# A change to a kernel

A Trainium2 kernel in Tile. Each change is traced through the code before it is run; then its result is given, and at the end why.

## The inputs

From the reference program:

~~~python
D_MODEL = 1024
BATCH = 1
SEQ = 512
DEPTH = 1
D_CONV = 1024
CONV_K = 31
D_RNN = 1280
LRU_HEADS = 16
LRU_BLOCK = D_RNN // LRU_HEADS
LRU_CONV_K = 4
LRU_C = 8.0
D_FF = ((int(math.ceil(8 * D_MODEL / 3)) + 255) // 256) * 256
IN_SPLITS = (2 * D_CONV, D_RNN, D_RNN, D_MODEL, D_MODEL)
D_IN = sum(IN_SPLITS)
EPS = 1e-6
kernel_name = "hybrid_conformer_conv_rglru_gated_block"
_drawn_inputs = setup_inputs
def setup_inputs(seed: int = 0) -> dict:
    key = jax.random.key(seed)
    ks = jax.random.split(key, 32)
    f32 = jnp.float32
    L = DEPTH
    def nrm(k, shape, fan_in, scale=1.0):
        return jax.random.normal(k, shape, f32) * (scale * fan_in ** -0.5)
    def small(k, shape, s=0.02):
        return jax.random.normal(k, shape, f32) * s
    x = jax.random.normal(ks[0], (BATCH, SEQ, D_MODEL), f32)
    a0 = jax.random.uniform(ks[16], (L, D_RNN), f32, 0.9, 0.999)
    lru_lambda = jnp.log(a0) - jnp.log1p(-a0)
    return {
        "x": x,
        "norm1_g": 1.0 + small(ks[1], (L, D_MODEL)),
        "w_in": nrm(ks[2], (L, D_MODEL, D_IN), D_MODEL),
        "b_in": small(ks[3], (L, D_IN)),
        "conv_dw_w": nrm(ks[4], (L, CONV_K, D_CONV), CONV_K),
        "conv_dw_b": small(ks[5], (L, D_CONV)),
        "conv_ln_g": 1.0 + small(ks[6], (L, D_CONV)),
        "conv_ln_b": small(ks[7], (L, D_CONV)),
        "conv_w_out": nrm(ks[8], (L, D_CONV, D_MODEL), D_CONV),
        "conv_b_out": small(ks[9], (L, D_MODEL)),
        "lru_conv_w": nrm(ks[10], (L, LRU_CONV_K, D_RNN), LRU_CONV_K),
        "lru_conv_b": small(ks[11], (L, D_RNN)),
        "lru_wa": nrm(ks[12], (L, LRU_HEADS, LRU_BLOCK, LRU_BLOCK), LRU_BLOCK),
        "lru_ba": small(ks[13], (L, D_RNN)),
        "lru_wx": nrm(ks[14], (L, LRU_HEADS, LRU_BLOCK, LRU_BLOCK), LRU_BLOCK),
        "lru_bx": small(ks[15], (L, D_RNN)),
        "lru_lambda": lru_lambda,
        "lru_w_out": nrm(ks[17], (L, D_RNN, D_MODEL), D_RNN),
        "w_mix_out": nrm(ks[18], (L, D_MODEL, D_MODEL), D_MODEL),
        "norm2_g": 1.0 + small(ks[19], (L, D_MODEL)),
        "ffn_w1": nrm(ks[20], (L, D_MODEL, D_FF), D_MODEL),
        "ffn_w3": nrm(ks[21], (L, D_MODEL, D_FF), D_MODEL),
        "ffn_w2": nrm(ks[22], (L, D_FF, D_MODEL), D_FF),
        "norm_f_g": 1.0 + small(ks[23], (D_MODEL,)),
    }
def setup_inputs(seed=0):
    import zlib
    import numpy as np
    out = dict(_drawn_inputs(seed))
    spreads = {}
    factors = {'norm1_g': 5.179,
     'b_in': 2.971,
     'conv_dw_b': 16.362,
     'conv_ln_g': 40.078,
     'conv_ln_b': 42.212,
     'conv_b_out': 30.379,
     'lru_conv_b': 11.073,
     'lru_ba': 41.321,
     'lru_bx': 35.742,
     'norm2_g': 16.303,
     'norm_f_g': 24.489}
    for name, (base, spread) in spreads.items():
        noise = np.random.default_rng([zlib.crc32(name.encode()), seed]).standard_normal(out[name].shape)
        drawn = base * np.exp(spread * noise) if base else spread * noise
        out[name] = __import__('jax').numpy.asarray(drawn.astype(out[name].dtype))
    for name, factor in factors.items():
        out[name] = (out[name] * factor).astype(out[name].dtype)
    return out
~~~

## The kernel

This version passes the check below. Parts that the changes do not touch are left out, as marked.

~~~python
from contextlib import ExitStack, nullcontext
import concourse.bass as bass
import concourse.tile as tile
from concourse import mybir
from concourse.masks import make_identity
from concourse._compat import with_exitstack
F32 = mybir.dt.float32
F32R = mybir.dt.float32r
AF = mybir.ActivationFunctionType
ALU = mybir.AluOpType
P = 128
T = 512
# ... lines 13 to 16 left out
KC = 31
KL = 4
EPS = 1e-6
LRU_C = 8.0
NH, HB = 16, 80
NT = T // P
ND = D // P
NR = DR // P
NF = DF // P
SLOTS, SHORT = 61, 5
RAW = 8
HL = 5
AHEAD = 4
WARM, WARM_LATER = 13, 5
PACK = HB // 2
ROWS_G = HB + PACK
MEAN_LAG, LAG = 9, 7
LANE_IN, LANE_OUT, XB_LAG, STEP_ROOM, LOAD_AHEAD, GATE_LAG = 3, 0, 1, 8.3, 2, 2
PIECES = 3
SEVEN = (1, 2, 3, 4, 5, 6, 7, 8, 9, 10)
BEGUN, BEGUN_LATER = (1, 2), (3,)
STORED = BEGUN + BEGUN_LATER
OUT_SUMS_OF = 2
SUMS_AT, SUMS_STEP, SUMS_LAG, STORE_LAG = 3, 5, 2, 2
STORED_LAG = 3
SUMS_OWN = 40
MIX_LATE_LAG, LATE_LAG = 2, 8
KEPT = {2: 1, 3: 2, 4: 3, 5: 4, 6: 5, 7: 6, 8: 7, 9: 7, 10: 7}
ROWS = [
    ("norm1_g", 8), ("b_in", 52), ("conv_dw_b", 8), ("conv_ln_g", 8), ("conv_ln_b", 8),
    ("conv_b_out", 8), ("lru_conv_b", 10),
    ("lru_lambda", 10), ("norm2_g", 8), ("lru_conv_w", 40),
    ("conv_dw_w", 248),
]
def head_rows(h):
    c0, c1, out = HB * h, HB * h + HB, []
    while c0 < c1:
        n = min(c1, P * (c0 // P + 1)) - c0
        out.append((c0 // P, c0 % P, c0 - HB * h, n))
# ... lines 56 to 58 left out
def tile_block(ctx, tc, a, out):
# ... lines 60 to 62 left out
    raws = pool("raws", RAW)
    hls = pool("hls", HL)
    psum = pool("psum", 6, space=bass.MemoryType.PSUM)
    psum2 = pool("psum2", 2, space=bass.MemoryType.PSUM)
    def tiles(tag, bufs):
        p_ = pool(tag, bufs)
        return lambda name, dtype=F32: p_.tile([P, T], dtype, tag=tag, name=name)
    longt, shortt = tiles("long", SLOTS), tiles("short", SHORT)
    def pairt(name, dtype=F32R):
        return longt(f"{name}h", dtype), longt(f"{name}l", dtype)
    def bank(name):
        return psum.tile([P, T], F32, tag="mm", name=name)
    def bank2(name):
        return psum2.tile([P, T], F32, tag="cv", name=name)
    vec, act, pe, pool_e = nc.vector, nc.scalar, nc.tensor, nc.gpsimd
    add = lambda o, x, y: vec.tensor_tensor(out=o, in0=x, in1=y, op=ALU.add)
    plus_on = lambda eng, o, x, y: eng.tensor_tensor(out=o, in0=x, in1=y, op=ALU.add)
    newest = {}
    put_off = []
    SYNC = mybir.DependencyInfo(mybir.DependencyClass.Sync, mybir.DependencyReason.DATA)
    def sub(eng, o, x, y):
        return eng.tensor_tensor(out=o, in0=x, in1=y, op=ALU.subtract)
    def split_to(h, l, full, eng, copy=act.copy):
        copy(h, full)
        if eng is None:
            put_off.append((l, full, h.bitcast(F32)))
            return h, l
        last = sub(eng, l, full, h.bitcast(F32))
        newest["sub" if eng is pool_e else "low"] = last.ins
        return h, l
    def first_parts(h, l, full):
        for cs in (slice(0, T), slice(T, 2 * T)):
            (pool_e.tensor_copy if cs.start else act.copy)(h[:, cs], full[:, cs])
            newest["sub"] = sub(pool_e, l[:, cs], full[:, cs], h[:, cs].bitcast(F32)).ins
        return h, l
    def copy_halves(h, full):
        act.copy(h[:, :T], full[:, :T])
        act.copy(h[:, T:], full[:, T:])
    def lows_put_off(behind):
        while put_off:
            with tc.issue_after(behind):
                sub(vec, *put_off.pop(0))
    def split(name, full, eng, p_=None, copy=act.copy):
        p_ = p_ or pairt(name)
        return split_to(*p_, full, eng, copy)
    chunks = []
    held = {}
    emitted = [0]
    loaded_raw = {}
    def wchunk(key, src, kt, cols, where="hl", lo=pool_e, after=None):
        chunks.append((key, src, kt, cols, where, lo, after))
    def load_chunk(i):
        key, src, kt, cols, where = chunks[i][:5]
        if callable(where):
            loaded_raw[i] = where()
            return
        raw = raws.tile([P, 1024], F32, tag="raw", name=f"raw_{key}")
        if i == 0:
            for k in range(0, kt, 4):
                nc.sync.dma_start(raw[:, k * cols : (k + 4) * cols].rearrange("p (k n) -> p k n", k=4), src[:, k : k + 4, :])
        elif callable(src):
            src(raw)
        else:
            newest["load"] = newest["any"] = nc.sync.dma_start(raw[:, : kt * cols].rearrange("p (k n) -> p k n", k=kt), src).ins
        loaded_raw[i] = raw
    def emit_chunk():
        key, src, kt, cols, where, lo, after = chunks[emitted[0]]
        if emitted[0] not in loaded_raw:
            load_chunk(emitted[0])
        raw = loaded_raw.pop(emitted[0])
        emitted[0] += 1
        n = kt * cols
        rv = raw[:, :n]
        if where == "gate":
            hl = hls.tile([P, 2, 1024], F32R, tag="hl", name=f"hl_{key}")
            h = hl[:, 0, :n]
            after(rv, h)
            held[key] = h
        elif where == "hl" or callable(where):
            hl = hls.tile([P, 2, 1024], F32R, tag="hl", name=f"hl_{key}")
            if emitted[0] == 1:
                h, l = first_parts(hl[:, 0, :n], hl[:, 1, :n], rv)
            else:
                h, l = split_to(hl[:, 0, :n], hl[:, 1, :n], rv, lo, act.copy if emitted[0] > 2 else copy_halves)
            held[key] = (h.rearrange("p (k n) -> p k n", k=kt), l.rearrange("p (k n) -> p k n", k=kt))
            if after:
                after()
        else:
            held[key] = [
                split_to(longt(f"{key}h{i}", F32R), longt(f"{key}l{i}", F32R), rv[:, i * T : (i + 1) * T], lo)
                for i in range(2)
            ]
    def emit_to(n):
        while emitted[0] < min(len(chunks), n):
            emit_chunk()
    def weights(key, ahead=AHEAD):
        i = next(i for i, c in enumerate(chunks) if c[0] == key)
        emit_to(i + 1 + ahead)
        newest["at"] = i
        return held.pop(key)
    w_in = a["w_in"][0].rearrange("(k p) n -> p k n", p=P)
    def w_in_chunk(m):
        wchunk(f"in{m}", w_in[:, :, m * P : (m + 1) * P], ND, P, lo=vec if len(chunks) == 1 else pool_e)
    GLU, RX, RG, GA, GB = 0, 16, 26, 36, 44
    gate_view = lambda v: v.rearrange("p (g e m n) -> p g e m n", g=2, e=2, m=2)
    def gate_chunk(q):
        def load(raw):
            v = gate_view(raw[:, :640])
            for g, name in enumerate(("lru_wa", "lru_wx")):
                w = a[name][0, 2 * q : 2 * q + 2]
                nc.sync.dma_start(v[PACK:ROWS_G, g, :, 0, :], w.rearrange("h r c -> r h c"))
                nc.sync.dma_start(v[:PACK, g].rearrange("p e m n -> p (e m) n"), w.rearrange("h (m r) c -> r (h m) c", m=2))
        def below(rv, h):
            x, y_ = (gate_view(v)[:ROWS_G] for v in (rv, h))
            act.copy(y_[:, :, :, 0, :], x[:, :, :, 0, :])
            sub(pool_e, y_[:, :, :, 1, :], x[:, :, :, 0, :], y_[:, :, :, 0, :].bitcast(F32))
            newest["sub"] = pool_e.tensor_copy(y_[:PACK, :, :, 1, :], x[:PACK, :, :, 1, :]).ins
        wchunk(f"gate{q}", load, 1, 640, where="gate", after=below)
    ORDER = """u0 u1 rx0 rx1 gb0 rx2 u2 gb1 h0 rx3 h1 h2 u3 rx4 h3 u4 h4 gb2 h5 rx5 h6 rg0 rx6 h7 u5 rx7 h8 gb3 rg1 rg2 rx8 h9 h10 rg3 gb4 u6 h11 rx9 h12 u7 h13 gb5 rg4 rg5 rg6 ga0 gb6 h14 ga1 gb7 ga2 rg7 h15 ga3 rg8 ga4 ga5 rg9 ga6 ga7""".split()
    ORDER = [(t.rstrip("0123456789"), int(t.lstrip("abcdefghijklmnopqrstuvwxyz"))) for t in ORDER]
    for kind, j in ORDER:
        if kind == "h":
            if j % 2 == 0:
                gate_chunk(j // 2)
        elif kind == "u":
            w_in_chunk(GLU + j)
            w_in_chunk(GLU + 8 + j)
        elif kind not in ("r", "g"):
            w_in_chunk({"rx": RX, "rg": RG, "gb": GB, "ga": GA}[kind] + j)
    lru_out = a["lru_w_out"][0].rearrange("(k p) n -> p k n", p=P)
    for j in range(8):
        for hf in range(2):
            wchunk(f"lo{j}_{hf}", lru_out[:, 5 * hf : 5 * hf + 5, j * P : (j + 1) * P], 5, P)
    conv_out = a["conv_w_out"][0].rearrange("(k p) n -> p k n", p=P)
    for j in [0, 4, 1, 5, 2, 6, 3, 7]:
        wchunk(f"co{j}", conv_out[:, :, j * P : (j + 1) * P], ND, P, lo=vec)
    dram = ctx.enter_context(tc.tile_pool(name="dram", bufs=1, space=bass.MemoryType.DRAM))
    IN_PLACE = ("t2", "t1", "t4", "t3")
    class Quartered:
        def __init__(self, name, w, kh, lo, parts=(), step=None, on_pool=(), put_off=()):
            self.name, self.w, self.kh = name, w, kh
            self.step = step or 1
            self.tile = lambda k, i: k + kh * i if self.step == 1 else 2 * k + i
            self.parts = {n: [None] * kh for n in parts}
            self.all_sums = {n: dram.tile([P, kh, T], F32, tag=f"{name}{n}", name=f"{name}{n}") for n in IN_PLACE if n not in parts}
            self.sums = {(n, k): v[:, k, :] for n, v in self.all_sums.items() for k in range(kh)}
            self.at = {}
            def quarter(n, k):
                if n[0] == "t":
                    assert self is mixq or out_made
                    return self.sums[n, k]
                i, h = int(n[1]) - 1, int(n[2]) - 1
                return w[:, self.tile(k, i), h * T : (h + 1) * T]
            def chunk(key, of):
                def load(raw_t):
                    for i, q in enumerate(of):
                        nc.sync.dma_start(raw_t[:, i * T : (i + 1) * T], quarter(*q))
                for i, q in enumerate(of):
                    self.at[q] = (f"{name}{key}", i)
                wchunk(f"{name}{key}", load, len(of), T, lo=None if key in put_off else pool_e if key in on_pool else lo)
            for p_ in (("b11", "t1", "b21"), ("t2", "t3", "b22"), ("t4",)):
                p_ = [n for n in p_ if n not in parts]
                for k in range(kh):
                    if len(p_) % 2 and k % 2 == 0:
                        chunk(f"{p_[-1]}_{k}", [(p_[-1], i) for i in (k, k + 1) if i < kh])
                    if len(p_) > 1:
                        chunk(f"{p_[0]}_{k}", [(n, k) for n in p_[:2]])
        def order(self):
            return [self.tile(k, i) for k in range(self.kh) for i in range(2)]
        def get(self, k, *names, ahead=AHEAD):
            out = []
            for n in names:
                if n in self.parts:
                    out.append(self.parts[n][k])
                    continue
                key, i = self.at[n, k]
                if key not in self.loaded:
                    self.loaded[key] = weights(key, ahead)
                h, l = self.loaded[key]
                out.append((h[:, i, :], l[:, i, :]))
            return out
        loaded = {}
        def make_sums(self, k):
            q = [raws.tile([P, 1024], F32, tag="raw", name=f"{self.name}ws{k}_{i}") for i in range(2)]
            for i, v in enumerate(q):
                nc.sync.dma_start(v, self.w[:, self.tile(k, i), :])
            (q11, q12), (q21, q22) = ((v[:, :T], v[:, T:]) for v in q)
            add(q22, q22, q12)
            add(q12, q12, q11)
            add(q11, q22, q11)
            add(q21, q21, q11)
            for n, v in (("t1", q12), ("t2", q11), ("t3", q22), ("t4", q21)):
                if n in self.parts:
                    self.parts[n][k] = split(f"{self.name}{n}{k}", v, vec)
                else:
                    nc.sync.dma_start(self.sums[n, k], v)
# ... lines 259 to 266 left out
    WHERE = {
        "b21": ("b2", 0, True), "b22": ("b2", 1, False), "t2": ("t0", 0, True),
        "t1": ("t0", 1, False), "t3": ("t1", 1, True), "t4": ("t1", 0, False),
    }
    def f_both(n, k, lo=vec):
        def load(raw_t):
            for i, w_ in enumerate((w1, w3)):
                if n[0] == "b":
                    src = f_quarter(n, k, w_, 0, 4)
                else:
                    c, e, _ = WHERE[n]
                    src = f_sums[k][:, i, int(c[1]), :].rearrange("p (k n) -> p k n", k=4)[:, :, e * P : (e + 1) * P]
                newest["any"] = nc.sync.dma_start(raw_t[:, i * T : (i + 1) * T].rearrange("p (k n) -> p k n", k=4), src).ins
        wchunk(f"f{n}_{k}", load, 8, P, lo=lo)
    def f_fly(k):
        q = {}
        def new(n):
            q[n] = raw_t = raws.tile([P, 1024], F32, tag="raw", name=f"raw_f{n}_{k}")
            for i, w_ in enumerate((w1, w3)):
                src = f_quarter(n, k, w_, 0, 4)
                newest["any"] = nc.sync.dma_start(raw_t[:, i * T : (i + 1) * T].rearrange("p (k n) -> p k n", k=4), src).ins
            return raw_t
        def first():
            raw_t = new("b11")
            new("b12")
            return raw_t
        def sums_32():
            with tc.issue_after(newest["low"]):
                add(q["b12"], q["b22"], q["b12"])
                add(q["b11"], q["b12"], q["b11"])
        def sums_14():
            with tc.issue_after(newest["low"]):
                sub(vec, q["b22"], q["b11"], q["b22"])
                add(q["b21"], q["b21"], q["b11"])
        for n, load, after in (
            ("b11", first, None), ("b21", lambda: new("b21"), None), ("b22", lambda: new("b22"), sums_32),
            ("t2", lambda: q["b11"], sums_14), ("t1", lambda: q["b22"], None), ("t3", lambda: q["b12"], None), ("t4", lambda: q["b21"], None),
        ):
            wchunk(f"f{n}_{k}", None, 8, P, where=load, lo=vec, after=after)
    def f_chunks(k, some=("b2", "t0", "t1")):
        for n in some:
            for i, w_ in enumerate((w1, w3)):
                if n == "b2":
                    src = w_[:, 4:8, 2 * k * P : 2 * (k + 1) * P]
                else:
                    src = f_sums[k][:, i, int(n[1]), :].rearrange("p (k n) -> p k n", k=4)
                wchunk(f"f{n}{i}_{k}", src, 4, 2 * P, lo=vec)
    def f_piece(k, i, c):
        quarters = (w1, w3)[i].rearrange("p (h n) c -> p n h c", n=2)[:, c, :, 2 * k * P : 2 * (k + 1) * P]
        return f"{k}_{i}_{c}", [quarters], f_sums[k][:, i].rearrange("p m (k c n) -> p c m k n", k=2, c=2)[:, c]
    def piece_load(name, halves, queue=nc.sync):
        raw = raws.tile([P, 1024], F32, tag="raw", name=f"fws{name}")
        n = 1024 // len(halves)
        for h, src in enumerate(halves):
            queue.dma_start(raw[:, h * n : h * n + n].rearrange("p (e n) -> p e n", n=256), src)
        return raw
    def piece_sums(raw, dest, eng):
        of = raw.rearrange("p (h k e n) -> p h e k n", h=2, k=2, e=2)
# ... lines 325 to 329 left out
    def piece_store(raw, dest, queue=nc.sync):
        dest = dest.rearrange("p m k n -> p (m k) n")
        return queue.dma_start(dest, raw.rearrange("p (m n) -> p m n", n=256))
    def make_f_sums():
# ... lines 334 to 336 left out
        while todo or sums_due or stores_due:
# ... lines 338 to 342 left out
            if todo and n >= next_at and len(sums_due) + len(stores_due) + (n < stored[0] + STORED_LAG) < PIECES:
                next_at += SUMS_STEP
                name, halves, dest = todo.pop(0)
                with tc.issue_after(newest["load"]):
                    raw = piece_load(name, halves)
                def sums(raw=raw, dest=dest, own=n >= SUMS_OWN):
                    with tc.issue_after(newest["sub"]):
                        piece_sums(raw, dest, pool_e)
                        if own:
                            piece_store(raw, dest, pool_e)
                            return
                    def stores():
                        with tc.issue_after(newest["load"]):
                            piece_store(raw, dest)
                    stores_due.append((emitted[0] + STORE_LAG, stores))
# ... lines 358 to 360 left out
    def dram_sums(quarter, sums):
        b11, b12, b21, b22 = (quarter(i, h) for i in range(2) for h in range(2))
        t1, t2, t3, t4 = (sums[n] for n in ("t1", "t2", "t3", "t4"))
        copy = lambda o, x: pool_e.dma_start(o, x)
        plus = lambda o, x: pool_e.dma_start(o, x, accum_op=ALU.add)
        return [(copy, t1, b11), (plus, t1, b12), (copy, t3, b12), (plus, t3, b22), (copy, t2, t3), (plus, t2, b11), (copy, t4, t2), (plus, t4, b21)]
    def out_sums():
# ... lines 368 to 372 left out
        for start, dst, src in (one for of in zip(*jobs) for one in of):
            tc.add_manual_dep(start(dst, src).ins, newest["low"].name, SYNC, reason="paced")
# ... lines 375 to 386 left out
        elif k in SEVEN:
# ... lines 388 to 402 left out
    at, col, parts = 0, {}, []
    for name, n in ROWS:
        col[name] = at
        src = a[name]
        src = src.rearrange("l k (c p) -> (l k c) p", p=P) if len(src.shape) == 3 else src.rearrange("l (c p) -> (l c) p", p=P)
        done = 0
# ... lines 409 to 420 left out
    def load_rows(i, queue=nc.sync):
        lo, m, src = parts[i]
# ... lines 423 to 426 left out
    wide = [raws.tile([P, 1024], F32, tag="raw", name=f"x{t}") for t in range(WIDE)]
# ... lines 428 to 450 left out
        for _ in range(n):
# ... lines 452 to 455 left out
    def rows_turned(c0, c1, pt=None):
# ... lines 457 to 461 left out
        at = c - c0 + h_row
# ... lines 463 to 467 left out
    def mm3(ps, ws, xs, lo_last=False):
# ... lines 469 to 476 left out
    def w_tiles(key, kt, ahead=AHEAD):
# ... lines 478 to 482 left out
        vec.tensor_scalar(out=ss[:, 0:1], in0=ss[:, 0:1], scalar1=1.0 / D, scalar2=EPS, op0=ALU.mult, op1=ALU.add)
# ... lines 484 to 498 left out
    def rstd_of(halves, junk, between=None):
# ... lines 500 to 503 left out
    def turn_half(name, rows, gname, dest, hf, bk, some):
        cs = slice(hf * 256, hf * 256 + 256)
        for c in some:
            ps = bk[c % len(bk)](f"{name}{hf}{c}")
            for t in range(2):
                src = rows[2 * hf + t][c // 4][:, (c % 4) * P : (c % 4 + 1) * P]
# ... lines 510 to 517 left out
    def turn_rows(t, ps, at=0, n=None):
        for c in range(ND) if n is None else (0, 1, 2, 3, 4, 7, 5, 6)[at : at + n]:
            b, at = spot(c, ps)
            at += P * (t % 2)
            pe.transpose(ps[b][:, at : at + P], xt[t][c // 4][:, (c % 4) * P : (c % 4 + 1) * P], ident)
    def turned_parts(hf, ps, some=range(ND)):
        cs = slice(hf * 256, hf * 256 + 256)
        for c in some:
            g = pc("norm1_g", c)
            b, at = spot(c, ps)
            p_ = ps[b][:, at : at + 256]
# ... lines 529 to 531 left out
    def parts_of(pair_tiles, cs=slice(0, T)):
        return [(h[:, cs], l[:, cs]) for h, l in pair_tiles]
    h1p = [pairt(f"h1{c}") for c in range(ND)]
# ... lines 535 to 538 left out
        vec.tensor_tensor_reduce(out=shortt(f"n1j{t}1"), in0=xt[t][1], in1=xt[t][1], scale=1.0 / D, scalar=EPS, op0=ALU.mult, op1=ALU.add, accum_out=ss[:, 1:2])
# ... lines 540 to 546 left out
        vec.tensor_scalar(out=xt[t][0][:, cs], in0=xt[t][0][:, cs], scalar1=r, scalar2=None, op0=ALU.mult)
    def first_sums(t):
        return root(t, half_sum(t))
    def scale_half(t, h, r, on_act=False):
        if on_act:
            act.activation(xt[t][h], xt[t][h], AF.Copy, scale=r)
        else:
            vec.tensor_scalar(out=xt[t][h], in0=xt[t][h], scalar1=r, scalar2=None, op0=ALU.mult)
    HALVES = [slice(0, 256), slice(256, 512)]
    EARLY = 2
    EARLY_IN = [(GLU + j + 8 * o) for j in range(EARLY) for o in range(2)]
    early = []
    def early_first(between):
        m = EARLY_IN[0]
        early.append((m, w_tiles(f"in{m}", ND, 0), bank(f"z{m}")))
        _, ws, ps = early[0]
        order = [(0, 0), (0, 1), (1, 0), (0, 2), (1, 1), (0, 3), (1, 2), (2, 0), (2, 1), (2, 2), (0, 4), (2, 3), (1, 3), (0, 5)]
        order += [(1, 4), (0, 6), (1, 5), (2, 4), (0, 7), (2, 5), (2, 6), (1, 6), (2, 7), (1, 7)]
        xs = parts_of(h1p, HALVES[0])
        for n, (m, c) in enumerate(order):
            (wh, wl), (xh, xl) = ws[c], xs[c]
            l, r = ((wh, xh), (wh, xl), (wl, xh))[m]
            pe.matmul(ps[:, HALVES[0]], l, r, start=n == 0, stop=n == len(order) - 1)
            if n == 0:
                between()
    def early_mm(i, hf):
        m = EARLY_IN[i]
        if hf == 0:
            early.append((m, w_tiles(f"in{m}", ND, 0), bank(f"z{m}")))
        _, ws, ps = early[i]
        mm3(ps[:, HALVES[hf]], ws, parts_of(h1p, HALVES[hf]), lo_last=hf == 0)
    def early_whole(i):
        m = EARLY_IN[i]
        early.append((m, w_tiles(f"in{m}", ND, 0), bank(f"z{m}")))
        mm3(early[i][2], early[i][1], parts_of(h1p), lo_last=True)
    ET = mybir.EngineType
    with tc.manual_schedule(engines={ET.PE, ET.Activation, ET.DVE, ET.SP, ET.Pool}):
        turned = [(bank if q < 5 else bank2)(f"tx0{q}") for q in range(6)]
# ... lines 585 to 587 left out
        turned.append(bank2("tx06"))
# ... lines 589 to 598 left out
        emit_to(1)
# ... lines 600 to 608 left out
        emit_to(2)
# ... lines 610 to 612 left out
        junk = [shortt(f"n1j3{h}") for h in range(2)]
# ... lines 614 to 616 left out
        turned = [(bank2, bank)[q // 2](f"tx1{q}") for q in range(4)]
# ... lines 618 to 621 left out
        emit_to(3)
# ... lines 623 to 627 left out
        emit_to(4)
# ... lines 629 to 632 left out
        for m, n in ((GLU, 16), (GB, 8)):
# ... lines 634 to 638 left out
    h1 = parts_of(h1p)
    sm = consts.tile([P, 4, NR], F32, name="sm")
    c4, c8 = (consts.tile([P, NR], F32, name=n) for n in ("c4", "c8"))
    def decay_rates():
        lam = par[:, col["lru_lambda"] : col["lru_lambda"] + NR]
        ps = bank("sm")
        neg, ab, inv, po = (ps[:, i * NR : i * NR + NR] for i in range(4))
        lo, e, s, s2 = (sm[:, i, :] for i in range(4))
        vec.tensor_scalar(out=neg, in0=lam, scalar1=-1.0, scalar2=None, op0=ALU.mult)
        vec.tensor_tensor(out=ab, in0=lam, in1=neg, op=ALU.max)
        vec.tensor_scalar(out=lo, in0=neg, scalar1=0.0, scalar2=None, op0=ALU.max)
# ... lines 650 to 652 left out
        vec.tensor_tensor(out=s, in0=inv, in1=e, op=ALU.mult)
        act.activation(s2, s, AF.Square)
        n_terms = 9
        act.activation(po, s2, AF.Copy, scale=1.0 / (2 * n_terms - 1))
        for k in range(n_terms - 2, 0, -1):
            vec.scalar_tensor_tensor(out=po, in0=po, scalar=1.0 / (2 * k + 1), in1=s2, op0=ALU.add, op1=ALU.mult)
        vec.scalar_tensor_tensor(out=po, in0=po, scalar=1.0, in1=s, op0=ALU.add, op1=ALU.mult)
        vec.scalar_tensor_tensor(out=po, in0=po, scalar=2.0, in1=lo, op0=ALU.mult, op1=ALU.add)
        vec.tensor_scalar(out=c8, in0=po, scalar1=-LRU_C / 2, scalar2=None, op0=ALU.mult)
        vec.tensor_scalar(out=c4, in0=po, scalar1=-LRU_C / 4, scalar2=None, op0=ALU.mult)
    def b_in(m):
        return pc("b_in", m)
    ready = {m: ps for m, _, ps in early}
    def in_mm(m):
        if m in ready:
            return ready.pop(m)
        ws = w_tiles(f"in{m}", ND, 0)
        ps = bank(f"z{m}")
        mm3(ps, ws, h1)
        return ps
    u, un, lanes, held_back = [], [], [], []
    ended, total = [], []
    at_step, room = [0], [0]
    def dw(c, s):
        return pc("conv_dw_w", (KC - 1 - s) * 8 + c)
    def conv_lane(k):
        for c in range(k, 8, 2):
            while len(u) <= c:
                yield False
            acc = bank2(f"cv{c}")
            act.activation(acc, u[c], AF.Identity, scale=dw(c, 0), bias=pc("conv_dw_b", c))
            for _ in range(LANE_IN):
                yield False
            for s in range(1, KC):
                vec.scalar_tensor_tensor(out=acc[:, s:], in0=u[c][:, : T - s], scalar=dw(c, s), in1=acc[:, s:], op0=ALU.mult, op1=ALU.add)
                yield True
            if len(ended) == 1:
                total.append(longt("lnmt"))
            if ended:
                vec.tensor_tensor(out=total[0], in0=total[0] if len(ended) > 1 else ended[0], in1=acc, op=ALU.add)
            ended.append(u[c])
            yield len(ended) > 1
            for _ in range(LANE_OUT):
                yield False
            act.copy(u[c], acc)
            yield False
    def column_mean(name, tot, scale):
        ps = bank2(f"{name}p")
        for i, v in enumerate(tot):
            pe.matmul(ps, onesr, v, start=i == 0, stop=i == 1)
        act.activation(ps, ps, AF.Copy, scale=scale)
        return ps
    def conv_norm():
        tot = split("lnms", total[0], vec)
        yield True
        for _ in range(MEAN_LAG):
# ... lines 709 to 712 left out
        for c in range(8):
            sub(vec, u[c], u[c], mean)
            q = tot if c == 0 else shortt(f"sq{c}")
            act.activation(q, u[c], AF.Square)
            yield True
            if c:
                vec.tensor_tensor(out=tot, in0=tot, in1=q, op=ALU.add)
# ... lines 720 to 722 left out
        for _ in range(LAG):
# ... lines 724 to 727 left out
        for _ in range(6):
            yield True
        for c in range(8):
            vec.tensor_tensor(out=u[c], in0=u[c], in1=rs, op=ALU.mult)
            yield True
            act.activation(u[c], u[c], AF.Silu, scale=pc("conv_ln_g", c), bias=pc("conv_ln_b", c))
            un.append(split(f"un{c}", u[c], vec))
# ... lines 735 to 737 left out
    def beside_one():
        for _ in range(4 * len(lanes)):
            lane = lanes.pop(0)
            made = next(lane, None)
            if made is not None:
                lanes.append(lane)
# ... lines 744 to 748 left out
    def run_beside(n):
        for _ in range(n):
            if not beside_one():
                break
            room[0] -= 1
    def later(steps, after=0):
        held_back.append([at_step[0] + after, steps])
    def run_due():
        active = [e for e in held_back if e[0] <= at_step[0]]
        for entry in active:
            held_back.remove(entry)
        while active:
            for entry in list(active):
                wait = next(entry[1], None)
                if wait is None or wait:
                    active.remove(entry)
                if wait:
                    held_back.append([at_step[0] + wait, entry[1]])
                if room[0] >= -2:
                    run_beside(1)
    def stt(cost=1, **k):
        room[0] -= cost
        return vec.scalar_tensor_tensor(**k)
    def tt(cost=1, **k):
        room[0] -= cost
        return vec.tensor_tensor(**k)
    def step(base, j):
        ps = in_mm(base + j)
        at_step[0] += 1
        room[0] = min(room[0], 0) + STEP_ROOM
        return ps
    def end_step():
        load_ahead()
        run_due()
        cast_ahead()
        run_beside(int(max(room[0], 0)))
# ... lines 785 to 787 left out
    def glu(j, pv, pg):
        act.activation(pv, pv, AF.Identity, scale=0.5, bias=b_in(GLU + j))
        sg = shortt(f"sg{j}")
        act.activation(sg, pg, AF.Tanh, scale=0.5, bias=b_in(GLU + 8 + j))
        yield 0
        uj = longt(f"u{j}")
        stt(out=uj, in0=sg, scalar=1.0, in1=pv, op0=ALU.add, op1=ALU.mult)
        u.append(uj)
    xb, xbp = {}, {}
    def rx(j, ps):
        act.activation(ps, ps, AF.Identity, bias=b_in(RX + j))
        o = longt(f"xb{j}")
        lw = lambda s: pc("lru_conv_w", (KL - 1 - s) * NR + j)
        act.activation(o, ps, AF.Identity, scale=lw(0), bias=pc("lru_conv_b", j))
        yield 0
        for s in range(1, KL):
            yield 0
            stt(out=o[:, s:], in0=ps[:, : T - s], scalar=lw(s), in1=o[:, s:], op0=ALU.mult, op1=ALU.add)
        xb[j], xbp[j] = o, pairt(f"xb{j}")
        yield XB_LAG
        act.copy(xbp[j][0], o)
        yield 0
        yield 0
        room[0] -= 1.5
        newest["sub"] = sub(pool_e, xbp[j][1], o, xbp[j][0].bitcast(F32)).ins
        later(move(ext_in, j), 1)
# ... lines 814 to 817 left out
    def ext_in(i):
        for h in range(P * i // HB, min(NH, (P * i + P - 1) // HB + 1)):
            if h not in ext:
                ext[h] = [longt(f"ext{h}_{m}", F32R) for m in range(2)]
            for tl, r, o, n in head_rows(h):
                if tl != i:
                    continue
                xh, xl = (v.bitcast(F32) for v in xbp[i])
                for m in range(2):
                    e = ext[h][m].bitcast(F32)
                    nc.sync.dma_start(e[PACK + o : PACK + o + n, :], xh[r : r + n, :])
                    a0, a1 = max(o, m * PACK), min(o + n, (m + 1) * PACK)
                    if a1 > a0:
                        to = a0 - m * PACK
                        nc.sync.dma_start(e[to : to + a1 - a0, :], xl[r + a0 - o : r + a1 - o, :])
                if tl == head_rows(h)[-1][0]:
                    gathered.add(h)
    turned_back, rows_back = {}, {}
    def heads(h, banks):
        for g, ps in enumerate(banks):
            t = longt(f"tg{h}_{g}")
            act.activation(t[:HB], ps[:HB], AF.Tanh, scale=0.5, bias=bh[:, g * NH + h : g * NH + h + 1])
            later(move(turn_back, h, g, t), 1)
            yield 0
    def turn_back(h, g, t):
        for tl, r, o, n in head_rows(h):
            if (tl, g) not in turned_back:
                turned_back[tl, g] = longt(f"th{tl}_{g}")
            nc.sync.dma_start(turned_back[tl, g][r : r + n, :], t[o : o + n, :])
            rows_back[tl] = rows_back.get(tl, 0) + n
            if rows_back[tl] == 2 * P:
                later(gates(tl), GATE_LAG)
    head_chunk = [None]
    def head_mms(h):
        if h % 2 == 0:
            head_chunk[0] = gate_view(weights(f"gate{h // 2}", 0))
        assert h in gathered
        banks = []
        for g in range(2):
            ps = bank(f"g{h}_{g}")
            for m in range(2):
                pe.matmul(ps[:HB], head_chunk[0][:ROWS_G, g, h % 2, m, :], ext[h][m][:ROWS_G], start=m == 0, stop=m == 1)
            banks.append(ps)
        return banks
    def gates(j):
        th, i_ = (turned_back.pop((j, g)) for g in range(2))
        r_ = bank(f"gr{j}")
        A = longt(f"ea{j}")
        act.activation(A, th, AF.Exp, scale=c8[:, j : j + 1], bias=c8[:, j : j + 1])
        act.activation(r_, th, AF.Tanh, scale=c4[:, j : j + 1], bias=c4[:, j : j + 1])
        yield 0
        stt(out=xb[j], in0=i_, scalar=1.0, in1=xb[j], op0=ALU.add, op1=ALU.mult)
        yield 0
        stt(out=r_, in0=A, scalar=1.0, in1=r_, op0=ALU.add, op1=ALU.mult)
        yield 0
        act.activation(A, r_, AF.Copy, bias=1.0)
        yield 0
        yield 0
        stt(out=th, in0=A, scalar=1.0, in1=r_, op0=ALU.add, op1=ALU.mult)
        rec[j] = A, th
        later(recur(j), 1)
    def cast_ahead():
        to = min(newest["at"] + AHEAD, emitted[0] + 2)
        emit_to(to)
    def load_ahead():
        at = newest["at"] + AHEAD
        for i in range(at, at + LOAD_AHEAD):
            if i < len(chunks) and i not in loaded_raw and i >= emitted[0]:
                load_chunk(i)
    rec, scanned = {}, []
    def recur(j):
        A, m2 = rec.pop(j)
        mu = bank(f"mu{j}")
# ... lines 891 to 894 left out
        tt(out=mu, in0=xb[j], in1=mu, op=ALU.mult)
        yield 0
        room[0] -= 2
        vec.tensor_tensor_scan(xb[j], A, mu, 0.0, op0=ALU.mult, op1=ALU.add)
        scanned.append(j)
    sgb, sga = [None] * 8, [None] * 8
    def sig(base, j, ps, dest, name):
        dest[j] = longt(f"{name}{j}")
        act.activation(dest[j], ps, AF.Sigmoid, bias=b_in(base + j))
        yield 0
    def half_sig(j, ps):
        sgb[j] = longt(f"sgb{j}")
        act.activation(sgb[j], ps, AF.Tanh, scale=0.5, bias=b_in(GB + j))
        yield 0
    y = [None] * NR
    def rg(j, ps):
        while j not in scanned:
            yield 1
        act.activation(ps, ps, AF.Gelu_apprx_tanh, bias=b_in(RG + j))
        yield 0
        yield 0
        tt(out=ps, in0=xb[j], in1=ps, op=ALU.mult)
        yield 0
        p_ = pairt(f"y{j}")
        act.copy(p_[0], ps)
        yield 0
        yield 0
        room[0] -= 1.2
        sub(vec, p_[1], ps, p_[0].bitcast(F32))
        y[j] = p_
    f_todo = [f_piece(k, i, c) for k in STORED for i in range(2) for c in range(2)]
    f_sums_steps = make_f_sums()
    out_made = []
    out_steps = out_sums()
    with tc.manual_schedule(engines={ET.PE, ET.Activation, ET.DVE, ET.SP}):
        for kind, j in ORDER:
            next(f_sums_steps, None)
            if kind == "u" and j < EARLY:
                for _ in glu(j, in_mm(GLU + j), in_mm(GLU + 8 + j)):
                    pass
                run_beside(2)
                emit_to(emitted[0] + 2)
                continue
            if kind == "u":
                pv = step(GLU, j)
                end_step()
                later(glu(j, pv, step(GLU + 8, j)), 1)
            elif kind == "rx":
                later(rx(j, step(RX, j)), 1)
            elif kind == "rg":
                later(rg(j, step(RG, j)), 1)
            elif kind == "gb":
                later(half_sig(j, step(GB, j)), 1)
            elif kind == "ga":
                later(sig(GA, j, step(GA, j), sga, "sga"), 1)
            elif kind == "h":
                later(heads(j, head_mms(j)))
                continue
            end_step()
        while held_back:
            at_step[0] += 1
            run_due()
    for j in range(8):
        ws = w_tiles(f"lo{j}_0", 5) + w_tiles(f"lo{j}_1", 5)
        ps = bank(f"yb{j}")
        mm3(ps, ws, y)
        vec.scalar_tensor_tensor(out=sgb[j], in0=sgb[j], scalar=1.0, in1=ps, op0=ALU.add, op1=ALU.mult)
        run_beside(7)
        next(f_sums_steps, None)
        if j in (2, 4, 6):
            mixq.make_sums(j // 2 - 1)
    yb = sgb
    run_beside(1000)
    LO, HI = HALVES
    class Sevenfold:
        def __init__(self, q, lag=0, behind=False):
            self.lag, self.kept, self.behind = lag, 0, behind
            self.q, self.uv, self.ops, self.waiting = q, [], [], []
            self.name, self.kh = q.name, q.kh
        def tile(self, j, make):
            k, i = (j % self.kh, j // self.kh) if self.q.step == 1 else divmod(j, 2)
            if i == 0:
                self.uv.append((longt(f"{self.name}u{k}"), longt(f"{self.name}v{k}")))
            for dst, cs in zip(self.uv[k], HALVES):
                make(cs, dst[:, HALVES[i]])
            if i:
                self.waiting.append((k, *self.uv[k]))
                self.release(self.kept)
        def release(self, keep=0):
            while len(self.waiting) > keep:
                self.pair(*self.waiting.pop(0))
        def pair(self, k, ua, va):
            n = self.name
            u_ = split(f"{n}us{k}", ua, vec)
            s1 = shortt(f"{n}s1{k}")[:, LO]
            sub(vec, s1, va[:, LO], va[:, HI])
            sp = longt(f"{n}s1p{k}", F32R)
            split_to(sp[:, LO], sp[:, HI], s1, vec)
            e = longt(f"{n}e{k}")
            sub(vec, e[:, HI], ua[:, LO], va[:, LO])
            sub(vec, va[:, LO], s1, ua[:, LO])
            add(e[:, LO], ua[:, HI], va[:, LO])
            self.ops.append((u_, sp, e, va))
        def product(self, banks, i, x_, w_, start, stop, again=False, cs=slice(0, T)):
            (xh, xl), (wh, wl) = x_, w_
            ts = slice(i * P, (i + 1) * P)
            for n, (l_, r_) in enumerate(((xh, wh), (xh, wl), (xl, wh))):
                pe.matmul(banks[i][:, cs], l_[:, ts], r_[:, cs], start=start and n == 0, stop=stop and n == 2, skip_group_check=again)
        def run(self, sums, begun, end):
            n, kh, get = self.name, self.kh, self.q.get
            quarter = lambda p_, cs: tuple(v[:, cs] for v in p_)
            plus = lambda t, h, b_: add(sums[t][h], b_, sums[t][h])
            less = lambda t, h, b_: sub(vec, sums[t][h], sums[t][h], b_)
            late, last_sum = [], None
            def split_late():
                k = len(late)
                if k < kh:
                    late.append((split(f"{n}eb{k}", self.ops[k][2], vec), split(f"{n}vb{k}", self.ops[k][3], vec)))
            r1, r2 = ([bank(f"{n}{r}{i}") for i in range(2)] for r in ("r1", "r2"))
            r5 = [bank2(f"{n}r5{i}") for i in range(2)]
            for k in range(kh):
                wb21, wb11, wt1 = get(k, "b21", "b11", "t1")
                u_, sp, e, va = self.ops[k]
                todo = [(r1, quarter(u_, LO), wb11), (r2, quarter(u_, HI), wb21), (r5, (sp[:, LO], sp[:, HI]), wt1)]
                ends = k == kh - 1
                order = [(r, i) for i in range(2) for r in (0, 1)] + [(2, 0), (2, 1)] if ends and not self.behind else [(r, i) for r in range(3) for i in range(2)]
                for r, i in order:
                    self.product(todo[r][0], i, *todo[r][1:], k == 0, ends)
                    if ends and r < 2:
                        last_sum = plus(i, 0, todo[r][0][i]).ins
                if k >= self.lag:
                    with tc.issue_after(last_sum) if last_sum and self.behind else nullcontext():
                        split_late()
                begun(k)
            r7, r2 = ([bank(f"{n}{r}{i}") for i in range(2)] for r in ("r7", "r3"))
            def second(k, wb22, wt2, wt3):
                e, va = late[k]
                todo = [(r7, quarter(e, HI), wt3), (r1, quarter(va, LO), wt2), (r2, quarter(e, LO), wb22)]
# ... lines 1033 to 1036 left out
            def third(i, ks, closing=kh - 1, cs=slice(0, T), banks=None, opening=None):
                for k in ks:
                    self.product(banks or r1, i, quarter(late[k][1], HI), *get(k, "t4"), k == opening, k == closing, not banks, cs)
            for k in range(kh - 1):
                second(k, *get(k, "b22", "t2", "t3"))
                split_late()
                if k == 0 or k == kh - 2:
                    lows_put_off(newest["low"] if k else last_sum)
# ... lines 1045 to 1049 left out
            last = get(kh - 1, "b22", "t2", "t3", ahead=AHEAD - 1)
            end(lambda: second(kh - 1, *last), plus, less, r1, r2, r7, third)
    m7 = Sevenfold(mixq, MIX_LATE_LAG, True)
    for n, j in enumerate(mixq.order()):
        ws = w_tiles(f"co{j}", ND)
        ps = bank(f"ya{j}")
        mm3(ps, ws, un)
        o = sga[j]
        vec.scalar_tensor_tensor(out=o, in0=ps, scalar=pc("conv_b_out", j), in1=o, op0=ALU.add, op1=ALU.mult)
        m7.tile(j, lambda cs, dst: add(dst, o[:, cs], yb[j][:, cs]))
        if n == 0:
            mixq.make_sums(3)
        if n == 5:
            x2 = [[longt(f"x2{t}{h}") for h in range(2)] for t in range(NT)]
            for t in range(NT):
                for h in range(2):
                    nc.sync.dma_start(x2[t][h], x_nat[:, t, h * T : (h + 1) * T])
        next(f_sums_steps, None)
    for _ in f_sums_steps:
        pass
    h2p = [pairt(f"h2{c}") for c in range(ND)]
    xs = []
    f_full = []
    def full(dst, c, cs):
        newest["full"] = pool_e.tensor_tensor(out=dst, in0=h2p[c][0][:, cs].bitcast(F32), in1=h2p[c][1][:, cs].bitcast(F32), op=ALU.add).ins
    def mix_end(second, plus, less, r1, r2, r7, third):
        sc = [[longt(f"xs{t}{h}") for h in range(2)] for t in range(NT)]
        xs.extend(sc)
        begun = [rstd_begin(x2[t][0], sc[t][0], False) for t in range(2)]
        def scale(t, i, r):
            newest["scaled"] = vec.tensor_scalar(out=sc[t][i], in0=x2[t][i], scalar1=r, scalar2=None, op0=ALU.mult).ins
# ... lines 1081 to 1130 left out
    def f_inputs():
        for k in range(4):
            a1, a2 = f_full[k], f_full[k + 4]
# ... lines 1134 to 1136 left out
            s1, s2, s3, s4 = (v[:, cs] for v in g for cs in HALVES)
# ... lines 1138 to 1144 left out
    def f_product(k, got, ps, x_, w_, again=False, ahead=AHEAD, between=None):
# ... lines 1146 to 1181 left out
    class Seven:
# ... lines 1183 to 1192 left out
        def copy(self):
            self.c11 = shortt(f"c11_{self.k}")
            left_over(act.copy(self.c11, self.r1).ins)
# ... lines 1196 to 1201 left out
        def fourth(self, c):
            if c == 0:
                self.t4, self.r4 = weights(f"ft4_{self.k}", 0), bank(f"fr4_{self.k}")
            xh, xl = f_in["a22"][c]
# ... lines 1206 to 1212 left out
        def rest(self):
# ... lines 1214 to 1221 left out
            c12 = shortt(f"c12_{k}")
# ... lines 1223 to 1243 left out
            o7.waiting.append((k, u_, v_))
# ... lines 1245 to 1321 left out
        vec.tensor_scalar(out=o[1], in0=o[1], scalar1=r, scalar2=None, op0=ALU.mult)
# ... lines 1323 to 1325 left out
    def finish_both(plus, r1, third, ks):
        split = ks[-2]
        to = lambda cs, b_: add(x2[3][0][:, cs], b_[:, cs], x2[3][0][:, cs])
        with tc.manual_schedule(engines={ET.PE, ET.Activation, ET.DVE, ET.SP}):
# ... lines 1330 to 1350 left out
            x_ = x2[3][0]
# ... lines 1352 to 1409 left out
~~~

## The check

Each version is built for the chip and then run in the instruction-level simulator with its race detector on. The run must end, and the outputs must be finite and agree with the reference within bounds. A version can fail by a data race, a semaphore race, a deadlock, NaN or inf, wrong values, a read of memory that it has not written, or a refusal by the build. The simulator fills memory that was never written with NaN and refuses most reads of bytes that still belong to an earlier tile. Tile gives a tile its slot at its first write; tiles of one tag take their slots in the order in which the code first writes them, while other ready work may be reordered; a deadlock over slots is found when the kernel is built.

## Change 1, to the kernel above

~~~diff
--- before.py
+++ after.py
@@ -33,6 +33,7 @@
 MEAN_LAG, LAG = 9, 7
 LANE_IN, LANE_OUT, XB_LAG, STEP_ROOM, LOAD_AHEAD, GATE_LAG = 3, 0, 1, 8.3, 2, 2
 PIECES = 3
+IN_SEVEN = (2, 3, 4, 5, 6, 7)
 SEVEN = (1, 2, 3, 4, 5, 6, 7, 8, 9, 10)
 BEGUN, BEGUN_LATER = (1, 2), (3,)
 STORED = BEGUN + BEGUN_LATER
@@ -161,6 +162,22 @@
         newest["at"] = i
         return held.pop(key)
     w_in = a["w_in"][0].rearrange("(k p) n -> p k n", p=P)
+    def in_pair_chunks(ms):
+        key, q = f"in{ms[0]}_{ms[1]}", {}
+        def quarters():
+            for c in range(2):
+                q[c] = raw = raws.tile([P, 1024], F32, tag="raw", name=f"raw_{key}_{c}")
+                for e, m in enumerate(ms):
+                    src = w_in[:, 4 * c : 4 * c + 4, m * P : (m + 1) * P]
+                    newest["load"] = newest["any"] = nc.sync.dma_start(raw[:, e * T : (e + 1) * T].rearrange("p (k n) -> p k n", k=4), src).ins
+            return q[0]
+        def sums():
+            b11, b12, b21, b22 = (q[c][:, e * T : (e + 1) * T] for c in range(2) for e in range(2))
+            with tc.issue_after(newest["sub"]):
+                for o, x, y_ in ((b22, b12, b22), (b12, b11, b12), (b11, b22, b11), (b21, b11, b21)):
+                    newest["sub"] = plus_on(pool_e, o, x, y_).ins
+        for n, kt, of, after in (("a", 4, quarters, None), ("b", 8, lambda: q[1], sums), ("c", 8, lambda: q[0], None), ("d", 8, lambda: q[1], None)):
+            wchunk(key + n, None, kt, P, where=of, after=after)
     def w_in_chunk(m):
         wchunk(f"in{m}", w_in[:, :, m * P : (m + 1) * P], ND, P, lo=vec if len(chunks) == 1 else pool_e)
     GLU, RX, RG, GA, GB = 0, 16, 26, 36, 44
@@ -184,6 +201,8 @@
         if kind == "h":
             if j % 2 == 0:
                 gate_chunk(j // 2)
+        elif kind == "u" and j in IN_SEVEN:
+            in_pair_chunks((GLU + j, GLU + 8 + j))
         elif kind == "u":
             w_in_chunk(GLU + j)
             w_in_chunk(GLU + 8 + j)
@@ -670,6 +689,71 @@
         ps = bank(f"z{m}")
         mm3(ps, ws, h1)
         return ps
+    LO, HI = HALVES
+    z_in = {n: [] for n in ("s1", "s2", "s3", "s4")}
+    z_in["a11"], z_in["a12"], z_in["a22"] = parts_of(h1p[:4], LO), parts_of(h1p[4:], LO), parts_of(h1p[4:], HI)
+    def z_inputs():
+        full = {}
+        def whole(c):
+            full[c] = longt(f"zf{c}")
+            plus_on(pool_e, full[c], *(v.bitcast(F32) for v in h1p[c]))
+        for k in range(4):
+            whole(k)
+            whole(k + 4)
+        for k in range(4):
+            a1, a2 = full[k], full[k + 4]
+            g = [longt(f"zs{k}_{i}") for i in range(2)]
+            s1, s2, s3, s4 = (v[:, cs] for v in g for cs in HALVES)
+            sub(vec, s1, a1[:, HI], a2[:, HI])
+            sub(vec, s2, s1, a1[:, LO])
+            p12 = pairt(f"zp{k}_0")
+            act.copy(p12[0], g[0])
+            yield
+            sub(vec, s3, a1[:, LO], a1[:, HI])
+            add(s4, a2[:, LO], s2)
+            p34 = pairt(f"zp{k}_1")
+            act.copy(p34[0], g[1])
+            yield
+            for n, p_, v in (("s1", p12, g[0]), ("s3", p34, g[1])):
+                sub(vec, p_[1], v, p_[0].bitcast(F32))
+                for i, cs in enumerate(HALVES):
+                    z_in[f"s{int(n[1]) + i}"].append(tuple(x[:, cs] for x in p_))
+            yield
+    def quarter_mm(ps, cs, x_, wh, wl, start=True, stop=True):
+        n = 0
+        for c, (xh, xl) in enumerate(z_in[x_]):
+            for l, r in ((wh[:, c, :], xh), (wh[:, c, :], xl), (wl[:, c, :], xh)):
+                pe.matmul(ps[:, cs], l, r, start=start and n == 0, stop=stop and n == 11, skip_group_check=True)
+                n += 1
+    def in_pair(ms):
+        key = f"in{ms[0]}_{ms[1]}"
+        y_, z_ = bank(f"zy{ms[0]}"), bank(f"zz{ms[0]}")
+        part = lambda h, i: (v[:, 4 * i : 4 * i + 4, :] for v in h)
+        c11, c12 = shortt(f"zc{ms[0]}"), shortt(f"zd{ms[0]}")
+        b = weights(key + "a", 0)
+        quarter_mm(y_, HI, "a11", *b)
+        b2 = weights(key + "b", 0)
+        quarter_mm(y_, LO, "a12", *part(b2, 0))
+        act.copy(c11[:, LO], y_[:, HI])
+        yield
+        t = weights(key + "c", 0)
+        quarter_mm(y_, HI, "s2", *part(t, 0), start=False)
+        quarter_mm(z_, LO, "s1", *part(t, 1))
+        act.copy(c11[:, HI], y_[:, HI])
+        act.copy(c12[:, HI], z_[:, LO])
+        add(y_[:, LO], y_[:, LO], c11[:, LO])
+        yield
+        t = weights(key + "d", 0)
+        quarter_mm(y_, HI, "s3", *part(t, 1), start=False)
+        quarter_mm(z_, LO, "s4", *part(b2, 1), start=False)
+        sub(vec, z_[:, HI], c12[:, HI], y_[:, HI])
+        yield
+        quarter_mm(y_, HI, "a22", *part(t, 0), start=False)
+        sub(vec, z_[:, LO], z_[:, LO], c11[:, HI])
+        room[0] -= 2
+        done.append((y_, z_))
+        yield
+    done = []
     u, un, lanes, held_back = [], [], [], []
     ended, total = [], []
     at_step, room = [0], [0]
@@ -924,6 +1008,7 @@
         y[j] = p_
     f_todo = [f_piece(k, i, c) for k in STORED for i in range(2) for c in range(2)]
     f_sums_steps = make_f_sums()
+    later(z_inputs())
     out_made = []
     out_steps = out_sums()
     with tc.manual_schedule(engines={ET.PE, ET.Activation, ET.DVE, ET.SP}):
@@ -935,7 +1020,20 @@
                 run_beside(2)
                 emit_to(emitted[0] + 2)
                 continue
-            if kind == "u":
+            if kind == "u" and j in IN_SEVEN:
+                halves = in_pair((GLU + j, GLU + 8 + j))
+                for n, _ in enumerate(halves):
+                    if n % 2 == 0:
+                        at_step[0] += 1
+                        room[0] = min(room[0], 0) + STEP_ROOM
+                    if n < 3:
+                        load_ahead()
+                        if n < 2:
+                            run_due()
+                        emit_to(min(newest["at"] + AHEAD, emitted[0] + 1))
+                        run_beside(2)
+                later(glu(j, *done.pop()), 1)
+            elif kind == "u":
                 pv = step(GLU, j)
                 end_step()
                 later(glu(j, pv, step(GLU + 8, j)), 1)
@@ -965,7 +1063,6 @@
             mixq.make_sums(j // 2 - 1)
     yb = sgb
     run_beside(1000)
-    LO, HI = HALVES
     class Sevenfold:
         def __init__(self, q, lag=0, behind=False):
             self.lag, self.kept, self.behind = lag, 0, behind
~~~

### Trace

1. The diff in order.
   - `IN_SEVEN` names six `u` steps, 2 to 7.
   - `in_pair_chunks` replaces two weight chunks by four. It uses two `raw` tiles of [128,1024] and four `hl` tiles.
   - The chunk list calls it for j in `IN_SEVEN`.
   - `LO, HI` move up. `z_in`, `z_inputs` (tag `long`), `quarter_mm` and `in_pair` (two `mm` banks, two `short` tiles) and `done` are new.
   - `later(z_inputs())` queues the operand sums.
   - The main loop drives `in_pair` for u2 to u7.
   - The old `LO, HI = HALVES` goes.

2. Names. `HALVES` is assigned before the first manual block, so the moved `LO, HI` has its value. `done = 0` in the row loop is rebound to `[]` before `in_pair` runs. `room` and `later` are bound when they are called. No fault here.

3. Chunks. Is each quarter what the reader expects? For chunk a, `quarters` loads q[0] = (b11 | b12) and q[1] = (b21 | b22) and returns q[0]. With kt=4, `n` = 512, so a = b11. Chunk b takes all of q[1], which is b21 and b22 unmodified, and `sums` is its `after`, called once the split of b is written. The sums give b22'=b12+b22, b12'=b11+b12, b11'=b11+b12+b22, b21'=b11+b12+b21+b22. Chunk c is then (t2 | t1) and chunk d is (t4 | t3). The adds run in place on SBUF on GpSimd, which is legal. They follow the reads of the splits through tile dependencies. `emit_chunk` accepts a callable `where`, and `load_chunk` stores `where()` in `loaded_raw` without using `src`. This closes.

4. Algebra, taking the four s operands as intended. s1=a21-a22, s2=s1-a11, s3=a11-a21, s4=a12+s2.
   - y HI: a11·b11 + s2·t2 + s3·t3 reduces to a21·b11 - a22·t2. Adding a22·t4 gives a21·b11 + a22·b21.
   - y LO: a12·b21 + c11 LO is right.
   - z HI: s1·t1 - (a21·b11 - a22·t2) = a21·b12 + a22·b22.
   - z LO: s1·t1 + s4·b22 - c11 HI = a11·b12 + a12·b22.
   All four are right if the lists `s1` to `s4` hold four entries each.

5. Accumulation flags. In y_, `quarter_mm(y_, HI, "a11")` starts at columns 256 to 511, then `quarter_mm(y_, LO, "a12")` starts in the same bank. By the Trainium skill on PSUM, a `first_mm` clears the written bits over the whole 2 KiB bank. The next matmul onto HI without start is the s2 product with `start=False`. The bits of HI are clear after the LO start, so would it overwrite M1? The first s2 matmul on HI would overwrite and later ones would add, so M1 = a11·b11 would be missing from HI. That would be a finite error, in a group carried past another group's start. It is a second suspicion, and it needs the s2 matmuls to exist at all.

6. Who fills `z_in["s1"]` to `z_in["s4"]`? They start as `[]`, and only `z_inputs` appends. It is queued by `later(z_inputs())` as [0, generator].
   The driver is `run_due`: `wait = next(entry[1], None)`, then `if wait is None or wait: active.remove(entry)`, then `if wait:` re-queue. A generator that still has work must yield 0 to stay in `active`, or a positive number to be re-queued. `glu`, `rx`, `gates` and `recur` all use `yield 0`, and `rg` uses `yield 1`.
   `z_inputs` uses a bare `yield`, whose value is None, the same value that means exhausted.

7. By hand. u0 and u1 `continue` without `run_due`. rx0 calls `end_step`, then `run_due` with `at_step[0]` = 1, so the entry is due and is taken out of `held_back`. The first `next` runs `whole` for 8 tiles, then for k=0 makes `s1`, `s2` and the high copy `p12[0]`, and reaches the first bare `yield`. `wait` is None, so `active.remove(entry)` runs. `if wait:` is false, so nothing is re-queued. No other reference resumes the generator.
   The `append` lines come after the second bare `yield` of the k=0 trip and are never reached. All four s lists stay empty for the rest of the build.

8. Could the bare yields of `in_pair` suffer likewise? Its driver is `enumerate(halves)`, which goes on whatever the value. It gives n = 0, 1, 2, 3 and then ends after `done.append`. That one closes.

9. First use, u2. `quarter_mm(y_, HI, "a11")` issues 12 matmuls and `"a12"` another 12, since both lists come straight from `h1p`. `act.copy(c11[:, LO], y_[:, HI])` reads written data. After the yield, `quarter_mm(y_, HI, "s2", start=False)` loops over `[]` and issues nothing. `quarter_mm(z_, LO, "s1")` also issues nothing.
   After the copy of `y_[:, HI]` comes `act.copy(c12[:, HI], z_[:, LO])`. The bank `zz2` has been named by `bank(...)`, but no instruction has written it. Its first access is this read.
   The first write to `z_` is later, `sub(vec, z_[:, HI], ...)`, and touches only columns 256 to 511. `sub(vec, z_[:, LO], z_[:, LO], c11[:, HI])` then reads columns 0 to 255, which still have no writer. The middle trip (u4) and the last (u7) repeat this with `zz4` and `zz7`.

10. This corrects the reach of step 5. With no s matmuls, HI of y_ is next met by the a22 product with `start=False` after the LO start, so M1 is overwritten there as well. That is finite damage, and it comes after the unwritten read.

11. Slots, briefly. Two raw tiles are held over four chunks out of 8 in `raws`. With the s lists filled, the `hl` tile of b would stay live until the s4 stage, with c and d beside it, out of 5. `long` receives 8 `zf` tiles, one `zs` and one `zp` half, since the rest are never written. The left-out liveness lines prevent a full total of `long`, and no printed line shows a cycle.

12. Weighing. The empty s lists are certain on every schedule, because the Python tracing alone decides them. Their first consequence is the ScalarE read of `z_[:, LO]` before any write. The tile has no bytes of its own then, or holds NaN fill or an earlier bank's data. The overwritten M1 comes second, as wrong values. The forecast is a read of memory that was never written, at the first copy out of `zz2`.

Verdict before the run: it reads memory that it has not written, or goes out of bounds (chance of passing: 2 in 100).

### Result

The version read memory that it had not written, or went out of bounds.

~~~text
RuntimeError: Attempt to read data for psum tensor zz2_761 (id: 26) accessed memory that's potentially conflicting with
  - z16_535 (line 75, id: 20)
~~~

## Trying a fix

Step 7 found this: the bare `yield` of `z_inputs` drops it from `run_due`, so `zz2` has no writer and its read meets `z16`'s bytes. Step 5's loss of a11·b11 is mended by running a12 first. A hand count of `long` near u7 exceeds `SLOTS`, so `IN_SEVEN` is shortened.

~~~diff
--- before.py
+++ after.py
@@ -34,5 +34,5 @@
 LANE_IN, LANE_OUT, XB_LAG, STEP_ROOM, LOAD_AHEAD, GATE_LAG = 3, 0, 1, 8.3, 2, 2
 PIECES = 3
-IN_SEVEN = (2, 3, 4, 5, 6, 7)
+IN_SEVEN = (2, 3, 4)
 SEVEN = (1, 2, 3, 4, 5, 6, 7, 8, 9, 10)
 BEGUN, BEGUN_LATER = (1, 2), (3,)
@@ -709,15 +709,15 @@
             p12 = pairt(f"zp{k}_0")
             act.copy(p12[0], g[0])
-            yield
+            yield 0
             sub(vec, s3, a1[:, LO], a1[:, HI])
             add(s4, a2[:, LO], s2)
             p34 = pairt(f"zp{k}_1")
             act.copy(p34[0], g[1])
-            yield
+            yield 0
             for n, p_, v in (("s1", p12, g[0]), ("s3", p34, g[1])):
                 sub(vec, p_[1], v, p_[0].bitcast(F32))
                 for i, cs in enumerate(HALVES):
                     z_in[f"s{int(n[1]) + i}"].append(tuple(x[:, cs] for x in p_))
-            yield
+            yield 0
     def quarter_mm(ps, cs, x_, wh, wl, start=True, stop=True):
         n = 0
@@ -732,7 +732,7 @@
         c11, c12 = shortt(f"zc{ms[0]}"), shortt(f"zd{ms[0]}")
         b = weights(key + "a", 0)
-        quarter_mm(y_, HI, "a11", *b)
         b2 = weights(key + "b", 0)
         quarter_mm(y_, LO, "a12", *part(b2, 0))
+        quarter_mm(y_, HI, "a11", *b)
         act.copy(c11[:, LO], y_[:, HI])
         yield
~~~

With `yield 0` one `run_due` finishes `z_inputs` before u2, so `zz2` is written before its copy. The a11 start now follows the a12 group, which no later matmul continues. The 16 `zp` tiles otherwise live beside `h1p` until u7, about 75 `long` tiles against 61; ending at u4 gives about 58. Left-out holders of `long` and the `raw` tiles shared with the `fws` pieces could still close a cycle of waits. Chance of passing: 57 in 100.

The patched version passed the check.

The run confirms that `z_inputs`, kept alive by `yield 0`, fills the s lists and that the shortened input product is right in the simulator (the patched version was not run on a chip). That cures the fault. It gives up u5, u6 and u7, half of `IN_SEVEN`. The count that "exceeds `SLOTS`" guesses at left-out lines. No run tested that cut or the a12-first order alone, so no run shows either to be necessary; the order rests on the written-bits rule of step 5.

## Why change 1 failed

The rule comes from the driver's own code: under `run_due`, a generator with work left must yield 0 or a positive number, since None means the end. Before the change the printed generators given to `later` yielded numbers, and u2 to u7 went through `in_mm`, whose `mm3` writes each bank before `glu` reads it.

A chip would be harmed too (not run): without the s products, z would be built from leftover PSUM contents.

The trace in hindsight. Steps 6 and 7 decided it, and step 9 carried them to the likely reading copy; these hold. Recounted: 12 matmuls for each a operand, four yields in `in_pair`, and the algebra of step 4 holds, as the passing run bears out for u2 to u4. Step 11 rested partly on left-out lines, and the slot totals for all six `u` steps with the s lists filled stay unsettled, since the patched version runs three. Steps 5 and 10 named a second fault, the LO start in y_ that makes the next HI matmul overwrite a11·b11. The Trainium skill's PSUM page supports it. The last sentence of step 5, that this loss needs the s2 matmuls to exist, is false: as step 10 says, without them the a22 product overwrites a11·b11 all the same. The patched version puts a12 first, so that fault never showed in a run of its own.

To carry over. When a new generator is handed to an existing step driver, check what each of its yields returns against the driver's test for the end, then check that the lists it fills are non-empty before the first loop over them issues the only write to a PSUM bank.
